# A change to a kernel

A Trainium2 kernel in raw Bass for eight cores. Each change is traced through the code before it is run; then its result is given, and at the end why.

## The inputs

From the reference program:

~~~python
D_MODEL = 1024
BATCH = 8
SEQ = 4096
DEPTH = 1
N_MEM = 256
GRID_W = 64
HEAD_DIM = 128
D_MIX = 2 * D_MODEL
A_WIDTH = D_MIX // 2
A_HEADS = A_WIDTH // HEAD_DIM
A_KV_HEADS = A_HEADS // 4
A_GROUP = A_HEADS // A_KV_HEADS
A_KV_WIDTH = A_KV_HEADS * HEAD_DIM
Q_BLOCK = 128
ROPE_AXIS_DIM = HEAD_DIM // 2
ROPE_THETA = 10000.0
B_WIDTH = D_MIX // 4
B_HEADS = B_WIDTH // HEAD_DIM
B_QKV_WIDTH = 3 * B_WIDTH
N_DIR = 2
CONV_K = 5
CHUNK = 64
M_WIDTH = D_MIX // 4
M_HEADS = M_WIDTH // HEAD_DIM
IN_WIDTHS = (A_WIDTH, A_KV_WIDTH, A_KV_WIDTH, B_QKV_WIDTH, N_DIR * B_HEADS, N_DIR * B_HEADS, M_WIDTH, D_MIX)
IN_WIDTH = A_WIDTH + 2 * A_KV_WIDTH + B_QKV_WIDTH + 2 * N_DIR * B_HEADS + M_WIDTH + D_MIX
EPS = 1e-6
def setup_inputs(seed: int = 0) -> dict:
    key = jax.random.key(seed)
    ks = jax.random.split(key, 16)
    f32 = jnp.float32
    nrm = lambda k, shp: jax.random.normal(k, shp, f32)
    dt = jnp.exp(jax.random.uniform(ks[8], (DEPTH, N_DIR, B_HEADS), f32, np.log(1e-3), np.log(1e-1)))
    return {
        "x": nrm(ks[0], (BATCH, SEQ, D_MODEL)),
        "mem": nrm(ks[1], (BATCH, N_MEM, D_MODEL)),
        "norm_pre_w": 1.0 + 0.02 * nrm(ks[2], (DEPTH, D_MODEL)),
        "w_in": nrm(ks[3], (DEPTH, D_MODEL, IN_WIDTH)) * D_MODEL ** -0.5,
        "q_norm_w": 1.0 + 0.02 * nrm(ks[4], (DEPTH, HEAD_DIM)),
        "k_norm_w": 1.0 + 0.02 * nrm(ks[5], (DEPTH, HEAD_DIM)),
        "conv_w": nrm(ks[6], (DEPTH, CONV_K, B_QKV_WIDTH)) * CONV_K ** -0.5,
        "a_log": jnp.log(jax.random.uniform(ks[7], (DEPTH, N_DIR, B_HEADS), f32, 1.0, 16.0)),
        "dt_bias": dt + jnp.log(-jnp.expm1(-dt)),
        "delta_norm_w": 1.0 + 0.02 * nrm(ks[9], (DEPTH, HEAD_DIM)),
        "mem_norm_w": 1.0 + 0.02 * nrm(ks[10], (DEPTH, D_MODEL)),
        "w_mem_kv": nrm(ks[11], (DEPTH, D_MODEL, 2 * M_WIDTH)) * D_MODEL ** -0.5,
        "w_out": nrm(ks[12], (DEPTH, D_MIX, D_MODEL)) * D_MIX ** -0.5,
        "norm_post_w": 1.0 + 0.02 * nrm(ks[13], (DEPTH, D_MODEL)),
    }
~~~

## The kernel

This version passes the check below. Parts that the changes do not touch are left out, as marked.

~~~python
import contextlib
import itertools
import math
import numpy as np
import concourse.bass as bass
import concourse.mybir as mybir
from concourse.bass_utils import run_bass_kernel_spmd
F32 = mybir.dt.float32
BF16 = mybir.dt.bfloat16
ALU = mybir.AluOpType
AF = mybir.ActivationFunctionType
AX = mybir.AxisListType
# ... lines 13 to 18 left out
def hs(h):
    return slice(h * 128, (h + 1) * 128)
def half(p):
    return slice(64 * p, 64 * p + 64)
def v4(a):
    return a.rearrange("p (h d) -> p h d", h=4)
class Ctx:
    def __init__(self, nc, top, SL):
        self.nc, self.top, self.SL = nc, top, SL
        self.NT, self.NB = SL // 128, SL // 512
        self.pe, self.act, self.dve, self.pool, self.sp = nc.tensor, nc.scalar, nc.vector, nc.gpsimd, nc.sync
        def din(name, shape, dt=F32):
            return nc.dram_tensor(name, shape, dt, kind="ExternalInput").ap()
        def dscr(name, shape, dt=BF16):
            return nc.dram_tensor(name, shape, dt, kind="Internal").ap()
# ... lines 34 to 46 left out
        self.rope_d = din("rope", [128, 2 * SL])
        self.cst_d = din("cst", [128, 7 * 128])
        self.msk_d = din("msk", [128, 5 * 64])
# ... lines 50 to 56 stand in the diff
        self.y_s = dscr("y_s", [SL, 1536])
        self.grow_s = dscr("grow_s", [2, 2, 2, self.NT, 256], F32)
        self.ps = top.enter_context(nc.psum_tensor("ps", [128, 8, 512], F32))
        self.cst = self.tile(top, "cst", [128, 7, 128], F32)
        self.msk = self.tile(top, "msk", [128, 5, 64], F32)
        self.identb = self.tile(top, "identb", [128, 128], BF16)
        self.onesb = self.tile(top, "onesb", [128, 128], BF16)
        self.bones = self.tile(top, "bones", [128, 128], BF16)
        self.cb = self.tile(top, "cb", [128, 4], F32)
        self.gates = self.tile(top, "gates", [128, self.NT, 16], F32)
        self.GC = self.tile(top, "GC", [128, 2, self.NT, 4, 1], F32)
        self.BETA = self.tile(top, "BETA", [128, 2, self.NT, 4, 1], F32)
        self.ETAIL = self.tile(top, "ETAIL", [128, 2, 2, self.NT, 4, 1], F32)
        self.EDC = self.tile(top, "EDC", [128, 2, 2, self.NT, 4, 1], F32)
    def tile(self, st, name, shape, dt):
        return st.enter_context(self.nc.sbuf_tensor("sb_" + name, shape, dt))
    def sem(self, name):
# ... lines 74 to 79 stand in the diff
    c.cst_done = cst_done
    sp.dma_start(out=c.cst[:], in_=c.cst_d.rearrange("p (a b) -> p a b", a=7)).then_inc(cst_in, 16)
    sp.dma_start(out=c.msk[:], in_=c.msk_d.rearrange("p (a b) -> p a b", a=5)).then_inc(cst_in, 16)
# ... lines 83 to 87 left out
    dve.tensor_copy(c.identb[:], c.cst[:, 0, :]).then_inc(cst_done, 1)
    dve.tensor_copy(c.onesb[:], c.cst[:, 1, :]).then_inc(cst_done, 1)
    dve.tensor_copy(c.bones[:], c.cst[:, 4, :]).then_inc(cst_done, 1)
    dve.wait_ge(cst_done, 3)
    c.nc.all_engine_barrier()
def stage_front(c, hT, wst, wbf):
    NT, NB, SL = c.NT, c.NB, c.SL
    pe, act, dve, pool, sp = c.pe, c.act, c.dve, c.pool, c.sp
    ps = c.ps
    with contextlib.ExitStack() as st:
        T = lambda name, shape, dt: c.tile(st, name, shape, dt)
        NX = 3
        xt = [T("xt%d" % i, [128, 1024], F32) for i in range(NX)]
# ... lines 101 to 103 left out
        npre = c.npre
        nw = T("nw", [128, 4], F32)
# ... lines 106 to 119 stand in the diff
        f_par, f_wq, f_wv, f_rope = S("f_par"), S("f_wq"), S("f_wv"), [S("f_rope0"), S("f_rope1")]
        f_mm, f_val, f_sum = S("f_mm"), S("f_val"), S("f_sum")
        f_sq, f_ln, f_rs, f_vc = S("f_sq"), S("f_ln"), S("f_rs"), S("f_vc")
        f_ra, f_uv, f_q = S("f_ra"), S("f_uv"), [S("f_q0"), S("f_q1")]
        q_out, v_out = [S("q_out0"), S("q_out1")], [S("v_out0"), S("v_out1")]
        g_mm, g_cp = c.g_mm, c.g_cp
        w_in_v = c.w_in.rearrange("(kc p) n -> p kc n", p=128)
        NU = 5 * NB
# ... lines 128 to 130 left out
        def sp_program():
            def load_x(t):
                if t >= NX:
                    sp.wait_ge(n_hb, t - NX + 1)
                sp.dma_start(out=xt[t % NX][:], in_=c.x[t * 128:(t + 1) * 128, :]).then_inc(x_in[t % NX], 16)
            def load_rope(tb):
                if tb >= 2:
                    sp.wait_ge(f_ra, 4 * 5 * (tb - 1))
                sp.dma_start(out=rope[tb % 2][:], in_=c.rope_d.rearrange("p (a t) -> p a t", a=2)[:, :, tb * 512:(tb + 1) * 512]
                             ).then_inc(f_rope[tb % 2], 16)
            def store_q(u):
                tb, pr = u // 5, u % 5
                for k in range(2):
                    sp.wait_ge(f_q[k], u + 1)
                for h in range(2):
                    dst = c.qT_s[pr // 2][:, (2 * (pr % 2) + h) * SL:(2 * (pr % 2) + h + 1) * SL] if pr < 4 else c.kT_s[h]
# ... lines 147 to 154 stand in the diff
            for t in range(NX, 6):
                load_x(t)
            for u in range(NU):
                tb, pr = u // 5, u % 5
                if pr == 1 and tb + 1 < NB:
                    load_rope(tb + 1)
# ... lines 161 to 165 left out
                if pr >= 1:
                    store_v(4 * tb + pr - 1)
            store_q(NU - 2)
            store_q(NU - 1)
            for i in range(2):
                sp.wait_ge(q_out[i], 32 * (NU // 2))
                sp.wait_ge(v_out[i], 16 * (NT // 2))
        def pool_program():
            pool.dma_start(out=npre[:, :, 0], in_=c.npre_d).then_inc(f_par, 16)
# ... lines 175 to 182 stand in the diff
                    pool.tensor_tensor(wq[:, :, 2 * pr + s, :].rearrange("p k (a m) -> p k a m", m=32), src,
                                       npre[:].unsqueeze(3).to_broadcast([128, 8, 4, 32]), ALU.mult).then_inc(f_wq, 1)
            pool.wait_ge(c.w_in_sem[0], 16)
# ... lines 186 to 191 stand in the diff
            cast(1, 3, 1, 256)
# ... lines 193 to 199 stand in the diff
                pool.dma_start(out=wst[i][:], in_=w_in_v[:, :, 1536 + 512 * i:2048 + 512 * i]).then_inc(c.w_in_sem[i], 16)
            def scale_v(u):
# ... lines 202 to 204 left out
                pool.tensor_tensor(qst[u % 2][:, 1], ra[u % 2][:, 1], rs[u % 2][:], ALU.mult).then_inc(f_q[1], 1)
            for u in range(NU):
                b = u % 2
                pool.wait_ge(f_ra, 4 * (u + 1))
                pool.tensor_tensor(ra[b][:, 0], ra[b][:, 0], ra[b][:, 2], ALU.subtract).then_inc(f_uv, 1)
                pool.tensor_tensor(ra[b][:, 1], ra[b][:, 1], ra[b][:, 3], ALU.add).then_inc(f_uv, 1)
# ... lines 211 to 213 left out
            pool.wait_ge(f_uv, 2 * NU)
            scale_v(NU - 1)
            for i in range(2):
                pool.wait_ge(c.w_in_sem[i], 32 + 16 * (1 - i))
                pool.tensor_tensor(wbf[i][:], wst[i][:], npre[:].to_broadcast([128, 8, 512]), ALU.mult).then_inc(c.w_bf, 1)
        def pe_program():
# ... lines 220 to 232 left out
            def values(t):
                if t == 0:
# ... lines 235 to 243 stand in the diff
                tb, pr = u // 5, u % 5
                if pr == 0:
                    pe.wait_ge(n_ev[0], 2 * (tb + 1))
                    pe.wait_ge(n_ev[1], 2 * (tb + 1))
                pe.wait_ge(f_wq, 2 * (pr + 1))
                for s in range(2):
                    if u >= 2:
                        pe.wait_ge(f_ra, 4 * (u - 2) + 2 * s + 2)
                    for kc in range(8):
                        i = pe.matmul(ps[:, bk(u, s), :], wq[:, kc, 2 * pr + s, :], hT[:, kc, tb * 512:(tb + 1) * 512],
                                      start=(kc == 0), stop=(kc == 7))
                    i.then_inc(f_mm, 1)
                if u >= 1:
# ... lines 257 to 275 stand in the diff
                act.activation(out=junk[:], in_=xt[t % NX][:], func=AF.Square, accum_out=ss[:, t, 0:1]).then_inc(n_ss, 1)
                act.wait_ge(n_ss, 3 * t + 1)
# ... lines 278 to 280 left out
            def evac(t):
                act.wait_ge(n_tr, t + 1)
                act.copy(*hTv(t)).then_inc(n_ev[0], 1)
            def root(u):
                act.wait_ge(f_sum, u + 1)
                if u >= 1:
# ... lines 287 to 296 stand in the diff
                    evac(t - 1)
            for t in range(4, 6):
                stats(t)
            for u in range(NU):
                tb, pr = u // 5, u % 5
# ... lines 302 to 307 left out
                    stats(tile_of(u) + 2)
                if u >= 1:
# ... lines 310 to 325 stand in the diff
                if t >= 2:
                    dve.wait_ge(n_tr, t - 1)
                dve.tensor_scalar(hb[t % 2][:], xt[t % NX][:], ss[:, t, 2:3], None, ALU.mult).then_inc(n_hb, 1)
# ... lines 329 to 331 left out
            def scale_u(u):
                dve.wait_ge(f_rs, u + 1)
                dve.wait_ge(f_uv, 2 * (u + 1))
# ... lines 335 to 347 stand in the diff
                wcol = nw[:, 0:2] if pr < 4 else nw[:, 2:4]
                if pr == 0:
                    dve.wait_ge(f_rope[tb % 2], 16 * (tb // 2 + 1))
# ... lines 351 to 353 left out
                for s in range(2):
                    dve.wait_ge(f_sq, 2 * u + s + 1)
                    for k in range(2):
                        dve.scalar_tensor_tensor(out=ra[b][:, (0, 3)[k] if s == 0 else (2, 1)[k]], in0=ps[:, bk(u, s), :],
                                                 scalar=wcol[:, s:s + 1], in1=rope[tb % 2][:, k if s == 0 else 1 - k],
                                                 op0=ALU.mult, op1=ALU.mult).then_inc(f_ra, 1)
# ... lines 360 to 373 left out
def stage_proj(c, hT, wst, wbf):
    NT, NB, SL = c.NT, c.NB, c.SL
    pe, act, dve, pool, sp = c.pe, c.act, c.dve, c.pool, c.sp
    ps = c.ps
    with contextlib.ExitStack() as st:
        T = lambda name, shape, dt: c.tile(st, name, shape, dt)
# ... lines 380 to 399 left out
        rec, pT, mq, yst = rsd[0], halves(rsd[1]) + halves(rsd[2]), halves(rsd[3]), halves(lnv[0])
        th = sl
        S = c.sem
# ... lines 403 to 406 left out
        npre, w_in_sem, w_bf, g_cp = c.npre, c.w_in_sem, c.w_bf, c.g_cp
# ... lines 408 to 422 left out
        w_in_v = c.w_in.rearrange("(kc p) n -> p kc n", p=128)
# ... lines 424 to 438 left out
        def pool_program():
# ... lines 440 to 459 left out
            for s in range(NBC):
                ct, tb = b_tile(s)
# ... lines 462 to 476 left out
        def sp_program():
            def store_m(b):
                sp.wait_ge(m_y, b + 1)
                sp.dma_start(out=c.mixT_s[b // NB][:, (b % NB) * 512:(b % NB + 1) * 512], in_=yst[b % 2][:]).then_inc(m_out[b % 2], 16)
            for t in range(2):
                sp.dma_start(out=mt[t][:], in_=c.mem[t * 128:(t + 1) * 128, :]).then_inc(m_t, 16)
            for s in range(NBC):
                ct, tb = b_tile(s)
# ... lines 485 to 488 left out
                sp.dma_start(out=c.bT_s[ct, :, tb * 512:(tb + 1) * 512], in_=fst[s % 4][:]).then_inc(f_out[s % 4], 16)
            for s in range(ZS):
                _, _, ct, tb = z_tile(s)
                sp.wait_ge(z_f, s + 1)
                sp.dma_start(out=c.szT_s[ct, :, tb * 512:(tb + 1) * 512], in_=fst[s % 4][:]).then_inc(f_out[s % 4], 16)
# ... lines 494 to 505 left out
        def gate_pe():
            pe.wait_ge(gt_g, 1)
            pe.wait_ge(c.cst_done, 2)
# ... lines 509 to 531 left out
        def gate_act_tail():
# ... lines 533 to 536 left out
            act.wait_ge(gt_cp, 2)
            for p in range(2):
# ... lines 539 to 545 stand in the diff
                    dve.tensor_copy(gab[half(p), :, ph], gv[half(p), :, ph ^ p]).then_inc(gt_ab, 1)
            dve.wait_ge(gt_ab, 4)
            dve.wait_ge(gt_in, 64)
            dve.tensor_tensor(gab[:, 0], gab[:, 0], dtbt[:].to_broadcast([128, 2, NT, 4]), ALU.add).then_inc(gt_ab, 1)
            dve.wait_ge(gt_A, 1)
            dve.tensor_scalar(nA[:], nA[:], -1.0, None, ALU.mult).then_inc(gt_A, 1)
            dve.wait_ge(gt_A, 2)
            dve.wait_ge(gt_u, 2)
            dve.tensor_tensor(Gt, gab[:, 0], nA[:].to_broadcast([128, 2, NT, 4]), ALU.mult).then_inc(gt_g, 1)
# ... lines 555 to 565 left out
        def pe_program():
            for s in range(NBC + 4):
# ... lines 568 to 574 left out
                if s < NBC:
                    ct, tb = b_tile(s)
# ... lines 577 to 586 left out
                if 0 <= v < NBC:
                    ct, tb = b_tile(v)
                    o = tb * 512
                    pe.wait_ge(b_pre, min(v + 2, (ct + 1) * NB))
# ... lines 591 to 620 left out
            for s in range(LZ):
# ... lines 622 to 624 left out
                if s < ZS:
                    g, cl, ct, tb = z_tile(s)
# ... lines 627 to 637 left out
                if b >= 0:
                    h, tb = b // NB, b % NB
# ... lines 640 to 728 left out
        def dve_program():
# ... lines 730 to 735 left out
            for s in range(NBC + 5):
# ... lines 737 to 740 left out
                if s < NBC:
                    ct, tb = b_tile(s)
# ... lines 743 to 751 left out
                if 0 <= m < NBC and b_tile(m)[0] < 8:
# ... lines 753 to 756 left out
                    dve.tensor_tensor(sl[f][:], ps[:, 2 + m % 4, :], rsd[f][:], ALU.mult).then_inc(b_sl, 1)
                e = s - 5
                if e >= 0 and b_tile(e)[0] < 8:
# ... lines 760 to 763 left out
                    dve.tensor_tensor(fst[f][:], sl[f][:], rsd[f][:], ALU.mult).then_inc(b_f, 1)
            gate_dve()
            for s in range(LZ):
                if s == GM + 2:
                    gate_dve_tail()
                if s < ZS:
                    dve.wait_ge(z_th, s + 1)
                    dve.wait_ge(f_out[s % 4], 16 * ((NBC + s) // 4))
                    dve.scalar_tensor_tensor(out=fst[s % 4][:], in0=th[s % 4][:], scalar=1.0, in1=ps[:, s % 3, :],
                                             op0=ALU.add, op1=ALU.mult).then_inc(z_f, 1)
                b = m_block(s, 2)
                if b >= 0:
# ... lines 776 to 780 left out
                    dve.tensor_tensor(yst[b % 2][:], ps[:, 6, :], rec[:], ALU.mult).then_inc(m_y, 1)
# ... lines 782 to 809 left out
def stage_main(c):
    NT, NB, SL = c.NT, c.NB, c.SL
    pe, act, dve, pool, sp = c.pe, c.act, c.dve, c.pool, c.sp
    ps, msk = c.ps, c.msk
    NCH, H = SL // 64, NT
    with contextlib.ExitStack() as st:
# ... lines 816 to 822 stand in the diff
        yq = [T("yq%d" % i, [128, 6, 128], BF16) for i in range(2)]
        BQ = [T("BQ%d" % i, [128, 12, 128], BF16) for i in range(3)]
# ... lines 825 to 843 left out
        ofst = T("ofst", [128, NT, 4, 128], BF16)
        osum = T("osum", [128, 4, 128], F32)
# ... lines 846 to 852 stand in the diff
        WS = max(1, SL // 64 // 32)
        S = c.sem
        a_kv, a_q, a_one = [S("a_kv0"), S("a_kv1")], [S("a_q0"), S("a_q1")], S("a_one")
        a_s, a_p, a_o, a_y = (S(n) for n in ("a_s", "a_p", "a_o", "a_y"))
        y_out = [S("y_out0"), S("y_out1")]
        d_bq, d_gr, d_eg = [S("d_bq%d" % i) for i in range(3)], [S("d_gr0"), S("d_gr1")], [S("d_eg0"), S("d_eg1")]
        d_y = [S("d_y0"), S("d_y1")]
# ... lines 860 to 875 left out
        acc = lambda j, a: ps[:, 3 + j, a * 129:a * 129 + 129]
# ... lines 877 to 894 left out
        def delta_sp():
            def load_bq(cc):
# ... lines 897 to 899 left out
                for p in range(2):
                    sp.dma_start(out=BQ[cc % 3][:, :, half(p)], in_=bcts[:, :, lo(cc)[p]]).then_inc(d_bq[cc % 3], 16)
            def load_gr(cc):
# ... lines 903 to 905 left out
                for p in range(2):
                    sp.dma_start(out=GR[cc % 2][half(p)].rearrange("p h i -> p (h i)"),
                                 in_=c.grow_s[0, ph, p, m:m + 1, :].to_broadcast([64, 256])).then_inc(d_gr[cc % 2], 16)
            def load_eg(cc):
# ... lines 910 to 912 left out
                for p in range(2):
                    sp.dma_start(out=EG[cc % 2][:, p].rearrange("d h i -> d (h i)"),
                                 in_=c.grow_s[1, ph, p, m:m + 1, :].to_broadcast([128, 256])).then_inc(d_eg[cc % 2], 16)
# ... lines 916 to 942 left out
        def delta_pe():
            def kt(cc):
# ... lines 945 to 1020 left out
            def z5(cc):
# ... lines 1022 to 1028 left out
                for p in range(2):
                    for h in range(4):
                        pe.matmul(Z[half(p), h], qg[cc % 2][:, h, half(p)], Sb[cc % 2][:, way(cc, p), h], start=(h == 0), stop=False)
                for h in range(4):
                    i = pe.matmul(Z[:, h], Ibd[cc % 3][:, h], vn[:, h], start=False, stop=(h == 3))
                i.then_inc(p_z5, 1)
            pe.wait_ge(a_one, 2)
            kt(0)
            yield
            kk(0)
            yield
            for s in range(NCH + 2):
# ... lines 1041 to 1069 left out
        def delta_dve():
            def kt(cc):
# ... lines 1072 to 1075 left out
            def kk(cc):
                dve.wait_ge(p_kk, cc + 1)
                dve.wait_ge(g_ea, cc + 1)
                dve.tensor_tensor(slots(W[0][:, :, 0]), byslot(ZQ[:, :, 1]), byslot(EA[cc % 2][:]), ALU.mult).then_inc(v_a0, 1)
                dve.wait_ge(e_i, cc + 1)
                for p in range(2):
                    dve.tensor_tensor(Ibd[cc % 3][half(p), :, half(p)], ZQ[half(p), :, 0], EI[cc % 2][half(p)], ALU.mult).then_inc(v_in, 1)
            def n0(s):
                dve.wait_ge(p_n0, s + 1)
                dve.tensor_copy(W[0][:, :, 2], XY[:, :, 2]).then_inc(v_n0, 1)
                dve.tensor_tensor(NI[0][:], XY[:, :, 2], eye, ALU.add).then_inc(v_n0, 1)
            def level(s, k):
                dve.wait_ge(p_l, 6 * s + k)
                if k <= 4:
                    dve.tensor_tensor(NI[k % 2][:], XY[:, :, 2], eye, ALU.add).then_inc(v_l, 1)
                    dve.tensor_copy(W[k % 2][:], XY[:, :, 0:3]).then_inc(v_l, 1)
                elif k == 5:
                    dve.tensor_tensor(NI[1][:], XY[:, :, 2], eye, ALU.add).then_inc(v_l, 1)
                    dve.tensor_copy(W[1][:, :, 1], XY[:, :, 1]).then_inc(v_l, 1)
                else:
                    for p in range(2):
                        dve.tensor_copy(byslot(Fbd[half(p), :, half(p)]), slots(XY[half(p), :, 1])).then_inc(v_f, 1)
# ... lines 1098 to 1214 left out
        def pool_program():
            def decay(cc):
# ... lines 1217 to 1223 left out
                pool.tensor_tensor(BS[:], msk[:, 2 + 2 * ph:3 + 2 * ph, :].to_broadcast([128, 4, 64]), col(c.BETA, cc, 64), ALU.mult).then_inc(g_bs, 1)
                pool.wait_ge(g_t, 2 * cc + 1)
                pool.tensor_tensor(tE[:], tE[:], msk[:, 1 + 2 * ph:2 + 2 * ph, :].to_broadcast([128, 4, 64]), ALU.add).then_inc(g_t, 1)
            def decay_a(cc):
# ... lines 1228 to 1231 left out
                pool.tensor_tensor(EA[cc % 2][:], EI[cc % 2][:], BS[:], ALU.mult).then_inc(g_ea, 1)
            def scaled(cc):
# ... lines 1234 to 1239 left out
                pool.tensor_tensor(v(kg[b][:]), v(BQ[cc % 3][:, 4:8]), eg, ALU.mult).then_inc(g_kq, 1)
                if cc >= 2:
                    pool.wait_ge(p_z5, cc - 1)
                pool.tensor_tensor(v(qg[b][:]), v(BQ[cc % 3][:, 0:4]), eg, ALU.mult).then_inc(g_kq, 1)
            def tail(cc):
# ... lines 1245 to 1247 left out
                for p in range(2):
                    pool.tensor_tensor(ktl[cc % 2][:, p], KV[cc % 2][:, 0:4], col(c.ETAIL[:, p], cc, 128), ALU.mult).then_inc(g_ktl, 1)
            def square(cc):
# ... lines 1251 to 1253 left out
                pool.tensor_tensor(osq[:], osum[:], osum[:], ALU.mult).then_inc(g_sq, 1)
            def load_wo(k):
                if k >= 1:
                    pool.wait_ge(w_cast, 4 * k)
                pool.dma_start(out=wos[:], in_=w_out_v[:, 4 * k:4 * k + 4, :]).then_inc(w_load, 16)
            def cast_wo(k):
                if k % 4 == 0:
                    pool.wait_ge(w_load, 16 * (k // 4 + 1 + 1))
                if 8 <= k < 12:
                    pool.tensor_tensor(c.wo[:, k, :], wos[:, k % 4, :], dwt[:, 0].to_broadcast([128, 1024]), ALU.mult).then_inc(w_cast, 1)
                else:
                    pool.tensor_copy(c.wo[:, k, :], wos[:, k % 4, :]).then_inc(w_cast, 1)
# ... lines 1266 to 1272 left out
            for s in range(NCH + 2):
                if s - 2 >= H:
                    square(s - 2)
                if s % WS == WS - 1 and s // WS < 16:
# ... lines 1277 to 1282 stand in the diff
                    scaled(s)
                    if s >= 1:
                        for p in range(2):
                            d = way(s, p)
                            pool.wait_ge(v_st, 2 * (s - 1) + way(s - 1, d) + 1)
                            pool.tensor_tensor(Sp[:, d], St[:, d], edc(s, p), ALU.mult).then_inc(g_sp, 1)
                if s + 2 < NCH:
                    decay_a(s + 2)
# ... lines 1291 to 1302 stand in the diff
                    sp.wait_ge(a_s, (b - 1) * HB)
                sp.dma_start(out=qt[b % 2][:, 0:w * 256], in_=c.qT_s[g][:, i0 * 128:(i0 + 2 * w) * 128]).then_inc(a_q[b % 2], 16)
            def store_q(b):
                sp.wait_ge(a_y, 4 * (b + 1))
                for head, t, n, k in stores[b]:
                    sp.dma_start(out=c.y_s[t * 128:(t + n) * 128, hs(head)].rearrange("(a t) d -> t a d", t=128),
                                 in_=yq[b % 2][:, k:k + n, :]).then_inc(y_out[b % 2], 16)
# ... lines 1310 to 1315 stand in the diff
                    store_q(b - 1)
                for k in range(phases(hh)):
                    next(delta, None)
            store_q(NBLK - 1)
            for _ in delta:
# ... lines 1321 to 1325 left out
        phases = lambda hh: counts[hh] - (counts[hh - 1] if hh > 0 else 0)
        pieces = lambda hh: upto[hh] - (upto[hh - 1] if hh > 0 else 0)
        def pe_program():
            def scores(hh):
# ... lines 1330 to 1341 stand in the diff
                scores(hh)
            for hh in range(NH):
                b, (kt, j) = hh // HB, order[hh % HB]
                g, _, w = blocks[b]
                pe.wait_ge(a_p, hh + 1)
                if hh + 3 < NH:
# ... lines 1348 to 1355 stand in the diff
                    next(delta, None)
            for _ in delta:
                pass
        def act_program():
            delta = delta_act()
            for hh in range(NH):
                act.wait_ge(a_s, hh + 1)
                w = blocks[hh // HB][2] * 128
                act.activation(out=pT[hh % NP][:, 0:w], in_=ps[:, hh % 3, 0:w], func=AF.Exp, scale=SCALE).then_inc(a_p, 1)
                if hh >= 2:
                    for k in range(phases(hh - 2)):
                        next(delta, None)
# ... lines 1368 to 1380 stand in the diff
                if b >= 2 and j == 0:
                    dve.wait_ge(y_out[b % 2], stored(b - 2))
                v = ps[:, 3 + j, 0:w * 129].rearrange("p (a e) -> p a e", a=w)
                t = slice(j * w, (j + 1) * w)
# ... lines 1385 to 1387 left out
                dve.tensor_tensor(yq[b % 2][:, t], v[:, :, 0:128], rec[b % 2][:, t].to_broadcast([128, w, 128]), ALU.mult).then_inc(a_y, 1)
# ... lines 1389 to 1401 left out
def stage_out(c):
    NT, NB, SL = c.NT, c.NB, c.SL
    pe, act, dve, pool, sp = c.pe, c.act, c.dve, c.pool, c.sp
    ps = c.ps
# ... lines 1406 to 1423 stand in the diff
        szv = c.szT_s.rearrange("c p t -> p c t")
        pin = lambda t: ps[:, (t % 2) * 2:(t % 2) * 2 + 2, :].rearrange("p a b -> p (a b)")
        ptr = lambda t, k: c.psb(4 + 2 * (t % 2) + k)
        def sp_program():
            def load_block(qb):
                if qb >= 2:
                    sp.wait_ge(o_mm, 4 * (qb - 1))
                    sp.wait_ge(o_mx, 8 * (qb - 1))
# ... lines 1432 to 1469 stand in the diff
                qb, sub = t // 4, t % 4
                if t + 1 < NT:
# ... lines 1472 to 1475 left out
                if t >= 2:
                    pe.wait_ge(o_y, t - 1)
# ... lines 1478 to 1491 left out
        def dve_program():
            def gate(t):
                qb, sub = t // 4, t % 4
                if sub == 0:
                    dve.wait_ge(o_m[qb % 2], 32 * (qb // 2 + 1))
                    dve.tensor_tensor(mm_t[qb % 2][:], mm_t[qb % 2][:], sz[qb % 2][:, 12:16, :], ALU.mult).then_inc(o_mz, 1)
                dve.wait_ge(o_tr, t + 1)
                if t >= 2:
                    dve.wait_ge(o_mm, t - 1)
                for k, (a0, a1) in enumerate(((0, 8), (8, 12))):
                    dve.tensor_tensor(mx[t % 2][:, a0:a1, :], ptr(t, k)[:, 0:(a1 - a0) * 128].rearrange("p (a i) -> p a i", a=a1 - a0),
                                      sz[qb % 2][:, a0:a1, hs(sub)], ALU.mult).then_inc(o_mx, 1)
            gate(0)
            dve.wait_ge(o_par, 16)
            for t in range(NT):
                if t + 1 < NT:
                    gate(t + 1)
                dve.wait_ge(o_rms, 3 * t + 3)
                if t >= 2:
# ... lines 1511 to 1516 stand in the diff
        act_program()
        dve_program()
        c.nc.all_engine_barrier()
def build_nc(SL=4096):
    nc = bass.Bass("TRN2", target_bir_lowering=False)
    with contextlib.ExitStack() as top:
        c = Ctx(nc, top, SL)
        stage_consts(c)
        with contextlib.ExitStack() as p12:
            hT = c.tile(p12, "hT", [128, 8, SL], BF16)
            c.npre = c.tile(p12, "npre", [128, 8, 1], F32)
            c.w_in_sem = [c.sem("w_in0"), c.sem("w_in1")]
            c.w_bf, c.g_mm, c.g_cp = c.sem("w_bf"), c.sem("g_mm"), c.sem("g_cp")
            wst = [c.tile(p12, "wst%d" % i, [128, 8, 512], F32) for i in range(2)]
            wbf = [c.tile(p12, "wbf%d" % i, [128, 8, 512], BF16) for i in range(2)]
# ... lines 1532 to 1537 stand in the diff
def host_consts(SL):
    t = np.arange(SL)
    inv = 10000.0 ** (-np.arange(0, 64, 2, dtype=np.float32) / 64.0)
# ... lines 1541 to 1544 left out
    rope = np.concatenate([np.tile(v.reshape(SL, 64).T, (2, 1)) for v in (cos, sin)], 1)
# ... lines 1546 to 1598 left out
def kernel(**inputs):
    SL = inputs["x"].shape[1]
# ... lines 1601 to 1605 left out
~~~

## The check

Each version is built for the chip and then run in the instruction-level simulator with its race detector on. The run must end, and the outputs must be finite and agree with the reference within bounds. A version can fail by a data race, a semaphore race, a deadlock, NaN or inf, wrong values, a read of memory that it has not written, or a refusal by the build. The simulator fills memory that was never written with NaN and refuses most reads of bytes that still belong to an earlier tile.

## Change 1, to the kernel above

~~~diff
--- before.py
+++ after.py
@@ -50,7 +50,7 @@
         self.out = nc.dram_tensor("out", [SL, 1024], F32, kind="ExternalOutput").ap()
         self.qT_s = dscr("qT_s", [2, 128, 4 * SL])
         self.kT_s = dscr("kT_s", [2, 128, SL])
-        self.v_s = dscr("v_s", [SL, 256])
+        self.v_s = dscr("v_s", [2, 128, self.NT, 130])
         self.bT_s = dscr("bT_s", [12, 128, SL])
         self.szT_s = dscr("szT_s", [16, 128, SL])
         self.mixT_s = dscr("mixT_s", [4, 128, SL])
@@ -74,6 +74,8 @@
         return self.top.enter_context(self.nc.semaphore(name))
     def psb(self, b):
         return self.ps[:, b, :].bitcast(BF16)
+def sz0(c):
+    return c.wos[:].rearrange("p a b -> p (a b)").bitcast(BF16).rearrange("p (a i) -> p a i", a=16)
 def stage_consts(c):
     dve, sp = c.dve, c.sp
     cst_in, cst_done = c.sem("cst_in"), c.sem("cst_done")
@@ -106,14 +108,14 @@
         wq = T("wq", [128, 8, 10, 128], BF16)
         wv = T("wv", [128, 8, 256], BF16)
         wg = T("wg", [128, 8, 16], BF16)
-        wgf = T("wgf", [128, 8, 16], F32)
         rope = [T("rope%d" % i, [128, 2, 512], F32) for i in range(2)]
         sq = [T("sq%d" % i, [128, 2, 512], BF16) for i in range(2)]
         rs = [T("rs%d" % i, [128, 512], F32) for i in range(2)]
+        wgf = rs[1][:, 0:128].rearrange("p (k n) -> p k n", k=8)
         ln = T("ln", [128, 512], F32)
         ra = [T("ra%d" % i, [128, 4, 512], F32) for i in range(2)]
         qst = [T("qst%d" % i, [128, 2, 512], BF16) for i in range(2)]
-        vst = [T("vst%d" % i, [128, 256], BF16) for i in range(2)]
+        vst = [T("vst%d" % i, [128, 2, 130], BF16) for i in range(2)]
         S = c.sem
         x_in = [S("x_in%d" % i) for i in range(NX)]
         n_ss, n_hb, n_tr, n_ev = S("n_ss"), S("n_hb"), S("n_tr"), [S("n_ev0"), S("n_ev1")]
@@ -147,8 +149,10 @@
                     sp.dma_start(out=dst[:, tb * 512:(tb + 1) * 512].rearrange("(s d) t -> d s t", s=2),
                                  in_=qst[u % 2][half(h)]).then_inc(q_out[u % 2], 16)
             def store_v(t):
+                if t == 0:
+                    sp.wait_ge(c.cst_done, 5)
                 sp.wait_ge(f_vc, t + 1)
-                sp.dma_start(out=c.v_s[t * 128:(t + 1) * 128, :], in_=vst[t % 2][:]).then_inc(v_out[t % 2], 16)
+                sp.dma_start(out=c.v_s[:, :, t, :].rearrange("g p e -> p g e"), in_=vst[t % 2][:]).then_inc(v_out[t % 2], 16)
             for t in range(NX):
                 load_x(t)
             load_rope(0)
@@ -175,8 +179,7 @@
             pool.dma_start(out=nw[:], in_=c.qkw_d).then_inc(f_par, 16)
             pool.dma_start(out=wst[0][:], in_=w_in_v[:, :, 0:512]).then_inc(c.w_in_sem[0], 16)
             pool.dma_start(out=wst[1][:], in_=w_in_v[:, :, 512:1024]).then_inc(c.w_in_sem[1], 16)
-            pool.dma_start(out=wgf[:], in_=w_in_v[:, :, 3072:3088]).then_inc(f_par, 16)
-            pool.wait_ge(f_par, 48)
+            pool.wait_ge(f_par, 32)
             def cast(k, pr, b, c0):
                 for s in range(2):
                     src = wst[b][:, :, c0:c0 + 256].rearrange("p k (a s m) -> p k a s m", s=2, m=32)[:, :, :, s, :]
@@ -186,6 +189,7 @@
             cast(0, 0, 0, 0)
             cast(0, 1, 0, 256)
             pool.wait_ge(f_wq, 4)
+            pool.dma_start(out=wgf, in_=w_in_v[:, :, 3072:3088]).then_inc(f_par, 16)
             pool.dma_start(out=wst[0][:], in_=w_in_v[:, :, 1024:1536]).then_inc(c.w_in_sem[0], 16)
             pool.wait_ge(c.w_in_sem[1], 16)
             cast(1, 2, 1, 0)
@@ -193,7 +197,8 @@
             pool.wait_ge(c.w_in_sem[0], 32)
             cast(2, 4, 0, 0)
             pool.tensor_tensor(wv[:], wst[0][:, :, 256:512], npre[:].to_broadcast([128, 8, 256]), ALU.mult).then_inc(f_wv, 1)
-            pool.tensor_tensor(wg[:], wgf[:], npre[:].to_broadcast([128, 8, 16]), ALU.mult).then_inc(f_wv, 1)
+            pool.wait_ge(f_par, 48)
+            pool.tensor_tensor(wg[:], wgf, npre[:].to_broadcast([128, 8, 16]), ALU.mult).then_inc(f_wv, 1)
             pool.wait_ge(f_wq, 10)
             pool.wait_ge(f_wv, 1)
             for i in range(2):
@@ -235,9 +240,20 @@
                     pe.wait_ge(f_wv, 1)
                 else:
                     pe.wait_ge(f_vc, t)
+                    pe.wait_ge(g_cp, t // 4)
                 for kc in range(8):
                     i = pe.matmul(ps[:, 7, 0:256], hT[:, kc, t * 128:(t + 1) * 128], wv[:, kc, :], start=(kc == 0), stop=(kc == 7))
                 i.then_inc(f_val, 1)
+            def gate(tb):
+                pe.wait_ge(f_wv, 2)
+                pe.wait_ge(f_vc, 4 * (tb + 1))
+                q = 2 * tb // NB
+                for k in range(8):
+                    ck = 8 * tb + k
+                    o = 256 + 16 * (k if q == 0 else 7 - k)
+                    for kc in range(8):
+                        i = pe.matmul(ps[half(q), 7, o:o + 16], hT[:, kc, ck * 64:ck * 64 + 64], wg[:, kc, :], start=(kc == 0), stop=(kc == 7))
+                i.then_inc(g_mm, 1)
             for t in range(4):
                 turn(t)
             for u in range(NU):
@@ -257,19 +273,12 @@
                     sums(u - 1)
                 if tile_of(u) < NT:
                     turn(tile_of(u))
+                if pr == 0 and tb >= 1:
+                    gate(tb - 1)
                 if pr >= 1:
                     values(4 * tb + pr - 1)
             sums(NU - 1)
-            pe.wait_ge(f_wv, 2)
-            for t in range(NT):
-                if t >= 4:
-                    pe.wait_ge(g_cp, t - 3)
-                else:
-                    pe.wait_ge(f_ra, 4 * NU)
-                for q, tk in enumerate((slice(t * 64, t * 64 + 64), slice(SL - 64 - t * 64, SL - t * 64))):
-                    for kc in range(8):
-                        i = pe.matmul(ps[half(q), t % 4, 0:16], hT[:, kc, tk], wg[:, kc, :], start=(kc == 0), stop=(kc == 7))
-                i.then_inc(g_mm, 1)
+            gate(NB - 1)
         def act_program():
             def stats(t):
                 act.wait_ge(x_in[t % NX], 16 * (t // NX + 1))
@@ -287,10 +296,17 @@
                     act.wait_ge(f_rs, u)
                 act.activation(out=ln[:], in_=ps[:, 4 + u % 2, :], func=AF.Ln, scale=1.0 / 128, bias=c.cb[:, 0:1]).then_inc(f_ln, 1)
                 act.wait_ge(f_ln, u + 1)
+                if u == 1:
+                    act.wait_ge(f_wv, 2)
                 if u >= 2:
                     act.wait_ge(f_q[0], u - 1)
                     act.wait_ge(f_q[1], u - 1)
                 act.activation(out=rs[u % 2][:], in_=ln[:], func=AF.Exp, scale=-0.5).then_inc(f_rs, 1)
+            def gate(tb):
+                q = 2 * tb // NB
+                t0 = 8 * tb if q == 0 else SL // 64 - 8 - 8 * tb
+                act.wait_ge(g_mm, tb + 1)
+                act.copy(c.gates[half(q), t0:t0 + 8, :], ps[half(q), 7, 256:384].rearrange("p (t n) -> p t n", t=8)).then_inc(g_cp, 1)
             for t in range(4):
                 stats(t)
                 if t >= 1 and (t - 1) % 2 == 0:
@@ -310,16 +326,16 @@
                     root(u - 1)
                 if tile_of(u) < NT and tile_of(u) % 2 == 0:
                     evac(tile_of(u))
+                if pr == 0 and tb >= 1:
+                    gate(tb - 1)
                 if pr >= 1:
                     t = 4 * tb + pr - 1
                     act.wait_ge(f_val, t + 1)
                     if t >= 2:
                         act.wait_ge(v_out[t % 2], 16 * (t // 2))
-                    act.copy(vst[t % 2][:], ps[:, 7, 0:256]).then_inc(f_vc, 1)
+                    act.copy(vst[t % 2][:, :, 0:128], ps[:, 7, 0:256].rearrange("p (g d) -> p g d", g=2)).then_inc(f_vc, 1)
             root(NU - 1)
-            for t in range(NT):
-                act.wait_ge(g_mm, t + 1)
-                act.copy(c.gates[:, t, :], ps[:, t % 4, 0:16]).then_inc(g_cp, 1)
+            gate(NB - 1)
         def dve_program():
             def normal(t):
                 dve.wait_ge(n_ss, 3 * t + 3)
@@ -335,13 +351,15 @@
                 if u >= 2:
                     dve.wait_ge(q_out[u % 2], 32 * (u // 2))
                 dve.tensor_tensor(qst[u % 2][:, 0], ra[u % 2][:, 0], rs[u % 2][:], ALU.mult).then_inc(f_q[0], 1)
+            for i in range(2):
+                dve.memset(vst[i][:, :, 128:130], 1.0).then_inc(c.cst_done, 1)
             for t in range(4):
                 normal(t)
                 if t >= 1 and (t - 1) % 2 == 1:
                     evac(t - 1)
             evac(3)
             normal(4)
-            dve.wait_ge(f_par, 48)
+            dve.wait_ge(f_par, 32)
             for u in range(NU):
                 tb, pr = u // 5, u % 5
                 b = u % 2
@@ -539,7 +557,7 @@
                 act.activation(out=c.ETAIL[half(p), p, :, :, :, 0], in_=tmpg[half(p)], func=AF.Exp).then_inc(gt_ev, 1)
         def gate_dve():
             dve.memset(c.ETAIL[:], 0.0)
-            dve.wait_ge(g_cp, NT)
+            dve.wait_ge(g_cp, NB)
             gv = c.gates[:].rearrange("p m (k d h) -> p k d m h", k=2, d=2)
             for p in range(2):
                 for ph in range(2):
@@ -816,7 +834,7 @@
         T = lambda name, shape, dt: c.tile(st, name, shape, dt)
         NP = 6
         kT = T("kT", [128, 2, SL], BF16)
-        vp = T("vp", [128, NT, 2, 130], BF16)
+        vp = T("vp", [128, 2, NT, 130], BF16)
         qt = [T("qt%d" % i, [128, 768], BF16) for i in range(2)]
         pT = [T("pT%d" % i, [128, 384], BF16) for i in range(NP)]
         rec = [T("rec%d" % i, [128, 6, 1], F32) for i in range(2)]
@@ -846,7 +864,7 @@
         osq = T("osq", [128, 4, 128], F32)
         sso = T("sso", [128, 3, 4, 1], F32)
         yb = [T("yb%d" % i, [128, 4, 128], BF16) for i in range(2)]
-        wos = T("wos", [128, 4, 1024], F32)
+        wos = c.wos
         dwt = T("dwt", [128, 1, 1], F32)
         w_load, w_cast = c.sem("w_load"), c.sem("w_cast")
         w_out_v = c.w_out.rearrange("(kc p) n -> p kc n", p=128)
@@ -1277,6 +1295,10 @@
                     cast_wo(s // WS)
                     if s // WS % 4 == 3 and s // WS < 15:
                         load_wo(s // WS // 4 + 1)
+                    if s // WS == 15:
+                        pool.wait_ge(w_cast, 16)
+                        pool.dma_start(out=sz0(c), in_=c.szT_s.rearrange("c p t -> p c t")[:, :, 0:512]).then_inc(c.o_m[0], 16)
+                        pool.dma_start(out=c.mm0[:], in_=c.mixT_s.rearrange("c p t -> p c t")[:, :, 0:512]).then_inc(c.o_m[0], 16)
                 if s + 2 < NCH:
                     decay(s + 2)
                 if s < NCH:
@@ -1291,12 +1313,13 @@
                 if s + 1 < NCH:
                     tail(s + 1)
         def sp_program():
-            for g in range(2):
-                sp.dma_start(out=kT[:, g], in_=c.kT_s[g]).then_inc(a_kv[g], 16)
-                if g == 0:
-                    sp.dma_start(out=qt[0][:], in_=c.qT_s[0][:, 0:768]).then_inc(a_q[0], 16)
-                sp.dma_start(out=vp[:, :, g, 0:128], in_=c.v_s[:, hs(g)].rearrange("(t p) d -> p t d", p=128)).then_inc(a_kv[g], 16)
+            def load_vp(g):
+                sp.dma_start(out=vp[:, g], in_=c.v_s[g]).then_inc(a_kv[g], 16)
+            sp.dma_start(out=qt[0][:], in_=c.qT_s[0][:, 0:768]).then_inc(a_q[0], 16)
+            sp.dma_start(out=kT[:, 0], in_=c.kT_s[0]).then_inc(a_q[0], 16)
             delta = delta_sp()
+            next(delta)
+            load_vp(0)
             def load_q(b):
                 g, i0, w = blocks[b]
                 if b >= 2:
@@ -1310,6 +1333,9 @@
             load_q(1)
             for hh in range(NH):
                 b, r = hh // HB, hh % HB
+                if hh == 8:
+                    sp.dma_start(out=kT[:, 1], in_=c.kT_s[1]).then_inc(a_kv[1], 16)
+                    load_vp(1)
                 if r == 2 and 1 <= b < NBLK - 1:
                     load_q(b + 1)
                 if r == 6 and b >= 1:
@@ -1330,12 +1356,11 @@
                 b, (n, j) = hh // HB, order[hh % HB]
                 g, _, w = blocks[b]
                 if hh % HB == 0:
-                    pe.wait_ge(a_q[b % 2], 16 * (b // 2 + 1))
+                    pe.wait_ge(a_q[b % 2], 16 * (b // 2 + 2 - b % 2))
                 if hh == NH // 2:
                     pe.wait_ge(a_kv[1], 32)
                 pe.matmul(ps[:, hh % 3, 0:w * 128], kT[:, g, n * 128:(n + 1) * 128], qt[b % 2][:, j * w * 128:(j + 1) * w * 128],
                           start=True, stop=True).then_inc(a_s, 1)
-            pe.wait_ge(a_kv[0], 32)
             pe.wait_ge(a_one, 1)
             delta = delta_pe()
             for hh in range(3):
@@ -1348,8 +1373,10 @@
                     scores(hh + 3)
                 if kt == 0 and b > 0:
                     pe.wait_ge(a_y, 4 * (b - 1) + 2 * j + 2)
+                if hh == 0:
+                    pe.wait_ge(a_kv[0], 16)
                 for a in range(w):
-                    i = pe.matmul(acc(j, a), pT[hh % NP][:, hs(a)], vp[:, kt, g, 0:129], start=(kt == 0 and a == 0),
+                    i = pe.matmul(acc(j, a), pT[hh % NP][:, hs(a)], vp[:, g, kt, 0:129], start=(kt == 0 and a == 0),
                                   stop=(kt == NT - 1 and a == w - 1))
                 i.then_inc(a_o, 1)
                 for k in range(pieces(hh)):
@@ -1368,13 +1395,12 @@
             for _ in delta:
                 pass
         def dve_program():
-            dve.memset(vp[:, :, :, 128:130], 1.0).then_inc(a_one, 1)
             dve.memset(Sp[:], 0.0)
             dve.memset(Sb[0][:], 0.0)
             for i in range(3):
                 dve.memset(Ibd[i][:], 0.0)
             dve.memset(Fbd[:], 0.0).then_inc(a_one, 1)
-            dve.wait_ge(a_one, 2)
+            dve.wait_ge(a_one, 1)
             delta = delta_dve()
             def normalise(b, j):
                 w = blocks[b][2]
@@ -1406,18 +1432,19 @@
     with contextlib.ExitStack() as st:
         T = lambda name, shape, dt: c.tile(st, name, shape, dt)
         wo = c.wo
+        NY, NX = 6, 4
         npost = T("npost", [128, 1024], F32)
-        ym = [T("ym%d" % i, [128, 12, 128], BF16) for i in range(3)]
-        mm_t = [T("mm%d" % i, [128, 4, 512], BF16) for i in range(2)]
-        sz = [T("sz%d" % i, [128, 16, 512], BF16) for i in range(2)]
+        ym = [T("ym%d" % i, [128, 12, 128], BF16) for i in range(NY)]
+        mm_t = [c.mm0, T("mm1", [128, 4, 512], BF16)]
+        sz = [sz0(c), T("sz1", [128, 16, 512], BF16)]
         mx = [T("mx%d" % i, [128, 12, 128], BF16) for i in range(2)]
-        xt = [T("xt6%d" % i, [128, 1024], F32) for i in range(2)]
+        xt = [T("xt6%d" % i, [128, 1024], F32) for i in range(NX)]
         yt = [T("yt%d" % i, [128, 1024], F32) for i in range(2)]
         junk = T("junk6", [128, 1024], BF16)
         ss = T("st6", [128, NT, 4], F32)
         S = c.sem
         o_par = S("o_par")
-        o_yin, o_m, o_x = [S("o_yin%d" % i) for i in range(3)], [S("o_m0"), S("o_m1")], [S("o_x0"), S("o_x1")]
+        o_yin, o_m, o_x = [S("o_yin%d" % i) for i in range(NY)], c.o_m, [S("o_x%d" % i) for i in range(NX)]
         o_tr, o_mx, o_mz, o_mm, o_rms, o_y, o_r = (S(n) for n in ("o_tr", "o_mx", "o_mz", "o_mm", "o_rms", "o_y", "o_r"))
         o_st = [S("o_st0"), S("o_st1")]
         mixv = c.mixT_s.rearrange("c p t -> p c t")
@@ -1432,38 +1459,42 @@
                 sp.dma_start(out=sz[qb % 2][:], in_=szv[:, :, qb * 512:(qb + 1) * 512]).then_inc(o_m[qb % 2], 16)
                 sp.dma_start(out=mm_t[qb % 2][:], in_=mixv[:, :, qb * 512:(qb + 1) * 512]).then_inc(o_m[qb % 2], 16)
             def load_y(t):
-                if t >= 3:
-                    sp.wait_ge(o_tr, t - 2)
-                sp.dma_start(out=ym[t % 3][:].rearrange("p h d -> p (h d)"), in_=c.y_s[t * 128:(t + 1) * 128, :]).then_inc(o_yin[t % 3], 16)
-            load_y(0)
-            load_block(0)
-            load_y(1)
+                if t >= NY:
+                    sp.wait_ge(o_tr, t - NY + 1)
+                sp.dma_start(out=ym[t % NY][:].rearrange("p h d -> p (h d)"), in_=c.y_s[t * 128:(t + 1) * 128, :]).then_inc(o_yin[t % NY], 16)
+            def load_x(t):
+                if t >= NX:
+                    sp.wait_ge(o_r, t - NX + 1)
+                sp.dma_start(out=xt[t % NX][:], in_=c.x[t * 128:(t + 1) * 128, :]).then_inc(o_x[t % NX], 16)
+            for t in range(4):
+                load_y(t)
+            load_x(0)
             load_block(1)
+            for t in range(4, NY):
+                load_y(t)
+            for t in range(1, NX):
+                load_x(t)
             for t in range(NT):
-                if t + 2 < NT:
-                    load_y(t + 2)
-                if t >= 2:
-                    sp.wait_ge(o_r, t - 1)
-                sp.dma_start(out=xt[t % 2][:], in_=c.x[t * 128:(t + 1) * 128, :]).then_inc(o_x[t % 2], 16)
+                if t + NY < NT:
+                    load_y(t + NY)
                 if t % 4 == 3 and t // 4 + 2 < NB:
                     load_block(t // 4 + 2)
+                if t + NX < NT:
+                    load_x(t + NX)
         def pool_program():
             pool.dma_start(out=npost[:], in_=c.npost_d).then_inc(o_par, 16)
             for t in range(NT):
-                pool.wait_ge(o_y, t + 1)
-                pool.wait_ge(o_x[t % 2], 16 * (t // 2 + 1))
-                pool.tensor_tensor(yt[t % 2][:], yt[t % 2][:], xt[t % 2][:], ALU.add).then_inc(o_r, 1)
                 pool.wait_ge(o_r, t + 1)
                 pool.dma_start(out=c.out[t * 128:(t + 1) * 128, :], in_=yt[t % 2][:]).then_inc(o_st[t % 2], 16)
             for i in range(2):
                 pool.wait_ge(o_st[i], 16 * (NT // 2))
         def pe_program():
             def turn(t):
-                pe.wait_ge(o_yin[t % 3], 16 * (t // 3 + 1))
+                pe.wait_ge(o_yin[t % NY], 16 * (t // NY + 1))
                 if t >= 2:
                     pe.wait_ge(o_mx, 2 * (t - 1))
                 for a in range(12):
-                    i = pe.transpose(ptr(t, a // 8)[:, hs(a % 8)], ym[t % 3][:, a, :], c.identb[:])
+                    i = pe.transpose(ptr(t, a // 8)[:, hs(a % 8)], ym[t % NY][:, a, :], c.identb[:])
                 i.then_inc(o_tr, 1)
             turn(0)
             for t in range(NT):
@@ -1511,6 +1542,9 @@
                     dve.wait_ge(o_st[t % 2], 16 * (t // 2))
                 dve.scalar_tensor_tensor(out=yt[t % 2][:], in0=pin(t), scalar=ss[:, t, 2:3], in1=npost[:],
                                          op0=ALU.mult, op1=ALU.mult).then_inc(o_y, 1)
+                dve.wait_ge(o_y, t + 1)
+                dve.wait_ge(o_x[t % NX], 16 * (t // NX + 1))
+                dve.tensor_tensor(yt[t % 2][:], yt[t % 2][:], xt[t % NX][:], ALU.add).then_inc(o_r, 1)
         sp_program()
         pool_program()
         pe_program()
@@ -1532,6 +1566,9 @@
             stage_front(c, hT, wst, wbf)
             stage_proj(c, hT, wst, wbf)
         c.wo = c.tile(top, "wo", [128, 16, 1024], BF16)
+        c.wos = c.tile(top, "wos", [128, 4, 1024], F32)
+        c.mm0 = c.tile(top, "mm0", [128, 4, 512], BF16)
+        c.o_m = [c.sem("o_m0"), c.sem("o_m1")]
         stage_main(c)
         stage_out(c)
     return nc
~~~

### Trace

**Step 1. Inventory, in the diff's order.**
- `v_s` goes from [SL, 256] to [2, 128, NT, 130]. `sz0(c)` is a bf16 view of `c.wos`.
- Front tiles: `wgf` becomes a view of `rs[1][:, 0:128]`, and `vst` becomes [128, 2, 130].
- `store_v` waits `cst_done` 5 and stores to the new layout.
- Pool: the `wgf` load moves after `f_wq` 4, and `f_par` is split into waits of 32 and 48.
- PE and ACT: gate matmuls move into bank 7, columns 256:384, one `g_mm`/`g_cp` per 512-token block. `values` gains a `g_cp` wait, and `root(1)` an `f_wv` wait.
- DVE front: two memsets of `vst` columns 128:130, and `f_par` 32.
- Proj: `gate_dve` waits `g_cp` NB.
- Main: `vp` is transposed to [128, 2, NT, 130], `wos` is taken from `c`, and pool prefetches block 0 of `sz` and `mm`. SP loads are reordered. `a_q`/`a_kv` counts change. The `vp` memset and its `a_one` increment go, and a DVE wait on `a_one` drops to 1.
- Out: six `ym` and four `xt` slots, the residual add moves to DVE, and `c.mm0`, `c.wos` and `c.o_m` are made in `build_nc`.

**Step 2. `v_s` and `vst`.** Can the ones columns be stored before they are written? `cst_done` holds 3 after the consts stage and its barrier, and the two memsets on DVE raise it to 5. SP waits 5 once, then `f_vc`. ACT writes `vst[..][:, :, 0:128]`, disjoint from 128:130. The source rearranges [128, 256] to [128, 2, 128]. The store is [128, 2, 130] on both sides. The load `vp[:, g]` from `c.v_s[g]` is [128, NT, 130] on both sides, and every t in 0..31 is stored. The bytes 128:130 are therefore 1.0 before any read in main.

**Step 3. `wgf` over `rs[1]`.** Does ACT overwrite the weights early? The first write of `rs[1]` is `root(1)`, which waits `f_wv` 2. The second `f_wv` increment belongs to the pool instruction that reads `wgf`. Pool's work before it waits only on loads and its own increments, so ACT's wait creates no cycle. On `f_par`, pool waits 32 before it issues the third load. DVE's 32 therefore means `npre` and `nw` landed, and 48 means `wgf` landed too. The view is 128 fp32 columns = 8 × 16. Closed by `act.wait_ge(f_wv, 2)`.

**Step 4. Gates in bank 7.** Can PE write while ACT reads the bank?
- Block 0: `gate(0)` at u=5 waits `f_vc` 4, so the copies of values 0..3 are over. ACT at u=5 waits `g_mm` 1, copies, and raises `g_cp` to 1. `values(4)` at u=6 waits `f_vc` 4 and `g_cp` 4//4 = 1.
- Middle: `gate(3)` at u=20 waits `f_vc` 16, and `values(16)` waits `g_cp` 4.
- Last: `gate(7)` waits `f_vc` 32 after `sums(NU - 1)`, and ACT's last copy follows `root(NU - 1)`.

Each 16-column group finishes before the next `start`. The PSUM page of the Trainium skill says such a start clears written-bits over the bank and quadrants, not data, so finished columns survive.

**Step 5. Gate indices.** With NB=8, q is 0 for tb 0..3 and 1 for 4..7. For q=0, chunk ck lands at index ck. For q=1, t0 = 56 − 8tb and the column is 7−k, so the index is 63 − ck. The old code read tokens `SL - 64 - t * 64`, chunk 63 − t, so the mapping is equal. tb=4 fills 24..31 and tb=7 fills 0..7. `g_cp` ends at 8, and `gate_dve` waits NB = 8. Any other wait on `g_cp` in unprinted proj lines cannot be judged.

**Step 6. Query and key counts in main.** For b=0 the wait is 16·(0+2−0) = 32: `qt[0]` and `kT[:, 0]`. For b=1 it is 16·(0+2−1) = 16. For b=2 it is 48, and that load is issued only after `a_s` reaches HB, hence after the 32 was met. `a_kv[0]` gets one load and the wait is 16 at hh=0, before the first use of `vp`. `a_kv[1]` gets two loads and the wait is 32. These agree.

**Step 7. `a_one`.** Before the change there were two increments, both on DVE: `dve.memset(vp[:, :, :, 128:130], 1.0).then_inc(a_one, 1)` and `dve.memset(Fbd[:], 0.0).then_inc(a_one, 1)`. The first is deleted. Which waits went with it? DVE's own wait becomes 1. PE's main wait was and is `pe.wait_ge(a_one, 1)`. There is a third, inside `delta_pe`, just before its first `kt(0)`:

`pe.wait_ge(a_one, 2)`

No hunk touches it. The counter now reaches 1 through the only printed increment. Could an unprinted line supply another? The diff adds none. If the old code had a third increment, the old DVE wait of 2 would no longer have stood for exactly its two memsets, and nothing printed suggests one.

**Step 8. Does PE reach that wait?** `delta_pe()` is a generator, so its body starts at the first `next(delta, None)` in PE's loop, or at the latest in the drain `for _ in delta: pass`. The drain runs unconditionally, so the wait is always in PE's stream, ahead of the delta matmuls. At run time PE stops there with `a_one` = 1. DVE's delta program then waits for PE increments such as `p_kk` and `p_n0`, ACT waits `a_s` for later scores, and SP and pool wait behind them. Nothing can raise `a_one` any more, because DVE issued its memsets at the start. The engines stay blocked for ever.

**Step 9. Prefetch through `wos`.** `sz0` needs 16·512·2 = 16,384 bytes, and `wos` has 4·1024·4 = 16,384. With WS=2, pool casts slice 15 at s=31, waits `w_cast` 16, then overwrites `wos`. `mm0` has no earlier user, and `o_m[0]` gets 32, which `gate(0)` waits for.

**Step 10. Out stage.** `load_y(6)` waits `o_tr` 1 and `load_x(4)` waits `o_r` 1. `load_block(2)` at t=3 waits `o_mm` 4 and `o_mx` 8. DVE waits `o_y` t+1 before its in-place add, and pool stores after `o_r` t+1. Slot counts t//6+1 and t//4+1 match. The `yt` slot is rewritten only after `o_st`. Printed out-stage tiles sum to roughly 130 KiB with `wo`, `wos` and `mm0`, far below 208 KiB. The main total cannot be formed.

**Step 11. Weighing.** The front, gate, `v_s`, prefetch and out-stage changes hold on the printed lines. The one fault is the unmatched `pe.wait_ge(a_one, 2)` in `delta_pe`. It is met on every schedule, early in `stage_main`, before any output is written. The forecast is a deadlock with PE stuck on `a_one`.

Verdict before the run: it deadlocks (chance of passing: 4 in 100).

### Result

The version deadlocked.

~~~text
DeadlockException: Deadlock detected!
simulate(): machine quiescent with 5 timeline(s) still parked — deadlock:
  Core 0: PE is stuck at I-12348 (EventSemaphore, just before kernel.py:971): a_one (Sem189) is 1 and must be >= 2. Everything found on this core that adds to it has run; DVE I-45136 (Memset, kernel.py:1402) is the last in program order.
  Core 0: DVE is stuck at I-45138 (EventSemaphore, just before kernel.py:1093): p_kt (Sem205) is 0 and must be >= 1. PE I-12357 (Matmult, kernel.py:971) would add 1, but comes 9 instructions after I-12348, where PE is stuck; 63 more instructions would add to it.
  Core 0: SP is stuck at I-11443 (EventSemaphore, just before kernel.py:925): g_t (Sem229) is 2 and must be >= 3. PL I-48674 (TensorTensor, kernel.py:1239) would add 1, but comes 5 instructions after I-48669, where PL is stuck; 125 more instructions would add to it.
  Core 0: ACT is stuck at I-39100 (EventSemaphore, just before kernel.py:1391): a_s (Sem190) is 5 and must be >= 6. PE I-12359 (Matmult, kernel.py:1362) would add 1, but comes 11 instructions after I-12348, where PE is stuck; 2810 more instructions would add to it.
  Core 0: PL is stuck at I-48669 (EventSemaphore, just before kernel.py:1267): v_kt (Sem214) is 0 and must be >= 1. DVE I-45139 (TensorCopy, kernel.py:1093) would add 1, but comes 1 instruction after I-45138, where DVE is stuck; 63 more instructions would add to it.
~~~

## Trying a fix

Step 7 found this fault: PE's report is `pe.wait_ge(a_one, 2)` in `delta_pe`, with `a_one` at 1 after the `Fbd` memset, its last increment. The DVE, SP, ACT and PL reports follow from PE's. The repair must count one increment there; no other printed wait on `a_one` asks for 2.

~~~diff
--- before.py
+++ after.py
@@ -1051,5 +1051,5 @@
                     i = pe.matmul(Z[:, h], Ibd[cc % 3][:, h], vn[:, h], start=False, stop=(h == 3))
                 i.then_inc(p_z5, 1)
-            pe.wait_ge(a_one, 2)
+            pe.wait_ge(a_one, 1)
             kt(0)
             yield
~~~

The remaining increment sits on the last of DVE's opening memsets, so a count of 1 still covers `Sb[0]`, `Ibd` and `Fbd` before the delta matmuls. The ones columns of `vp` now arrive by the load that `a_kv` counts. No space or other count changes. The risk is a fault in code the first run never reached, such as the prefetch into `sz0(c)` or the out stage's slots; their printed waits agree, so passing is likely. Chance of passing: 91 in 100.

The patched version stopped with an error in the simulator.

~~~text
RuntimeError: Attempt to update semaphore #181 o_m0 but it's being used by a software dma
~~~

### A second try, on top of the first

The first fault is gone; one that it hid shows. The message names `o_m0`. Change 1 lets Pool's two prefetches add to `c.o_m[0]`. In `stage_out` SP's `load_block(2)` adds to it too, so a semaphore used by a software DMA is updated from a hardware queue. The message names no updating instruction; that printed one fits. The other printed DMA semaphores each keep one issuer. The prefetch needs a counter only Pool's DMAs raise. `w_load` is one: `cast_wo(12)` waits 16 · 5 = 80, all its earlier loads, before the prefetch, which brings 112. It costs no further semaphore. `o_m[0]` then counts blocks 2, 4 and 6, giving 32 · ((qb + 1) // 2) for qb ≥ 1, and `gate(0)` waits for 112.

~~~diff
--- before.py
+++ after.py
@@ -868,4 +868,5 @@
         dwt = T("dwt", [128, 1, 1], F32)
         w_load, w_cast = c.sem("w_load"), c.sem("w_cast")
+        c.w_load = w_load
         w_out_v = c.w_out.rearrange("(kc p) n -> p kc n", p=128)
         WS = max(1, SL // 64 // 32)
@@ -1298,6 +1299,6 @@
                     if s // WS == 15:
                         pool.wait_ge(w_cast, 16)
-                        pool.dma_start(out=sz0(c), in_=c.szT_s.rearrange("c p t -> p c t")[:, :, 0:512]).then_inc(c.o_m[0], 16)
-                        pool.dma_start(out=c.mm0[:], in_=c.mixT_s.rearrange("c p t -> p c t")[:, :, 0:512]).then_inc(c.o_m[0], 16)
+                        pool.dma_start(out=sz0(c), in_=c.szT_s.rearrange("c p t -> p c t")[:, :, 0:512]).then_inc(w_load, 16)
+                        pool.dma_start(out=c.mm0[:], in_=c.mixT_s.rearrange("c p t -> p c t")[:, :, 0:512]).then_inc(w_load, 16)
                 if s + 2 < NCH:
                     decay(s + 2)
@@ -1525,5 +1526,8 @@
                 qb, sub = t // 4, t % 4
                 if sub == 0:
-                    dve.wait_ge(o_m[qb % 2], 32 * (qb // 2 + 1))
+                    if qb == 0:
+                        dve.wait_ge(c.w_load, 112)
+                    else:
+                        dve.wait_ge(o_m[qb % 2], 32 * ((qb + 1) // 2))
                     dve.tensor_tensor(mm_t[qb % 2][:], mm_t[qb % 2][:], sz[qb % 2][:, 12:16, :], ALU.mult).then_inc(o_mz, 1)
                 dve.wait_ge(o_tr, t + 1)
~~~

Only Pool's DMAs now raise `w_load`, and only SP's raise `o_m`. The prefetch is issued after the wait for 80, so it cannot disturb an earlier count, and 112 is reached only when both loads have landed. Blocks 1, 2, 3 and 4 wait for 32, 32, 64 and 64. The risk is a left-out line with another wait on `o_m` or another load on `w_load`; neither is likely. No space or semaphore is added. Chance of passing: 88 in 100.

The patched version passed the check.

The run confirms that both messages are gone and that the waits for 112 and for the recounted `o_m` suffice in the simulator; the patched version was not run on a chip. The patch cures both faults and keeps the prefetch. That 80 covers every earlier load on `w_load` rested partly on left-out lines. A separate semaphore for the prefetch was not tried. The three hunks of the second try were not tested one by one.

## Why change 1 failed

The rule for the first fault comes from the code and the first message: a wait needs increments that add up to the value it names. In the passing kernel the deleted `vp` memset supplied one of the two. A chip would hang too, since the Trainium skill's page on debugging hangs lists unsatisfiable semaphore waits as a cause; not run there.

The rule for the second fault is read from the simulator's refusal together with the printed code, since the message does not name the updating instruction: a semaphore that software DMAs from Pool use may not also be updated from a hardware queue. The Trainium skill's DMA page asks for one dedicated semaphore for DMA and says that DMAs issued from GpSimd are software-generated while those from SP are not. Before the change, SP alone issued the loads that raise `o_m0`. The counts on it agreed in the failing version as well, so counting could not show this fault. What a chip would do with the mixed semaphore is not shown.

The trace in hindsight. The forecast of a deadlock was right, and by the real cause. Step 7 decided it by listing the printed waits on `a_one` against the deleted increment, and step 8 showed that PE must reach the one that asks for 2.

Step 7's doubt about an increment in unprinted lines is settled by the first message, which finds none left to run.

Step 11 was wrong to call this the one fault. Step 9 counted 32 on `o_m[0]` correctly but did not ask which kind of queue raises it, so step 11's conclusion that the prefetch holds was false. The deadlock hid that fault until the first try.

Step 5 left open other `g_cp` waits in unprinted proj lines; the first run already got past them into `stage_main`. The patched version keeps the `wos` prefetch and the out-stage changes of steps 9 and 10, and it passed with them, the prefetch being counted on `w_load` instead of `o_m[0]`.

To carry over. When a change deletes an instruction that carries a semaphore increment, list every wait on that semaphore on all engines, including those inside generators, and compare each with the new total. Here one of three waits still asked for the old total. When a DMA moves to another engine, check also which kind of queue raises its semaphore: equal counts do not excuse mixing Pool's software DMAs with SP's hardware ones.
